# A change to a kernel

A Trainium2 kernel in raw Bass. Each change is traced through the code before it is run; then its result is given, and at the end why.

## The inputs

From the reference program:

~~~python
D_MODEL = 1024
BATCH = 1
SEQ = 512
DEPTH = 1
DEC_BATCH = 8
DEC_SEQ = 1
PAST_LEN = 256
PAGE_SIZE = 128
HEAD_DIM = 64
N_HEADS_A = 8
N_HEADS_B = 8
N_IDX_HEADS = 8
IDX_DIM = 64
TOPK_MAX = 256
D_FF = 4 * D_MODEL
Q_BLOCK = 128
FORGET_BIAS = 2.0
EPS = 1e-6
MASK_VALUE = -1e30
WIDTH_A = N_HEADS_A * HEAD_DIM
WIDTH_B = N_HEADS_B * HEAD_DIM
IN_SIZES = (WIDTH_A, WIDTH_A, WIDTH_A, WIDTH_B, WIDTH_B, WIDTH_B, N_IDX_HEADS * IDX_DIM, IDX_DIM, N_IDX_HEADS, N_HEADS_B, D_MODEL, D_MODEL)
D_IN = 3 * WIDTH_A + 3 * WIDTH_B + N_IDX_HEADS * IDX_DIM + IDX_DIM + N_IDX_HEADS + N_HEADS_B + 2 * D_MODEL
kernel_name = 'hybrid_dsa_fox_decode_step'
~~~

The reference program's inputs, by name, type and shape:

~~~text
x_prompt: float32 [1, 512, 1024]
x_sample: float32 [8, 1, 1024]
cache_k_a: float32 [1, 20, 128, 8, 64]
cache_v_a: float32 [1, 20, 128, 8, 64]
cache_k_idx: float32 [1, 20, 128, 64]
cache_k_b: float32 [1, 20, 128, 8, 64]
cache_v_b: float32 [1, 20, 128, 8, 64]
cache_logf_b: float32 [1, 20, 128, 8]
page_table: int32 [8, 2]
c_prompt: float32 [1, 1024]
c_sample: float32 [8, 1024]
w_ada: float32 [1, 1024, 6144]
b_ada: float32 [1, 6144]
g_norm1: float32 [1, 1024]
w_in: float32 [1, 1024, 5712]
b_forget: float32 [1, 8]
g_qa: float32 [1, 64]
g_ka: float32 [1, 64]
g_qb: float32 [1, 64]
g_kb: float32 [1, 64]
w_o_a: float32 [1, 512, 1024]
w_o_b: float32 [1, 512, 1024]
w_out: float32 [1, 1024, 1024]
g_norm2: float32 [1, 1024]
w_up: float32 [1, 1024, 4096]
w_down: float32 [1, 4096, 1024]
~~~

## The kernel

This version passes the check below. Parts that the changes do not touch are left out, as marked.

~~~python
from contextlib import ExitStack
import numpy as np
import concourse.bass as bass
from concourse import mybir
ALU = mybir.AluOpType
ACT = mybir.ActivationFunctionType
F32 = mybir.dt.float32
F32R = mybir.dt.float32r
I32 = mybir.dt.int32
AX_X = mybir.AxisListType.X
P = 128
DM = 1024
SEQ = 512
NS = 8
T = SEQ + NS
HALF = T // 2
H = 8
HD = 64
NCH = DM // P
# ... lines 20 to 23 left out
L = PAST + 1
TOPK_P = 128
TOPK_S = L // 4
FF = 4 * DM
EPS = 1e-6
# ... lines 29 to 34 left out
N_PAIRS = 8
T_SMALL, T_QI = 0, 1
T_PAIR = T_QI + 4
# ... lines 38 to 40 left out
STREAM = []
# ... lines 42 to 44 left out
N_ADA = sum(kind == "ada" for _, _, kind, _ in STREAM)
T_GATE = T_PAIR + len(STREAM) - 3
T_WO = T_GATE + 2 * NCH
T_ADA = T_WO + NCH
T_OUT = T_ADA + 32 - N_ADA
T_MLP = T_OUT + NCH
# ... lines 51 to 54 left out
SIDE = [(1, 6), (1, 7), (2, 6), (2, 7),
# ... lines 56 to 70 left out
def slot_before(p, s):
    return (p, s - 1) if s else (p - 1, SLOTS - 1)
# ... lines 73 to 76 left out
def dma_count(i):
    if i == T_SMALL:
        return 3
    return 2 if T_WO <= i < T_ADA else 1
# ... lines 81 to 83 left out
            return tile
        n -= count
# ... lines 86 to 92 stand in the diff
    ctx = ExitStack()
    with ctx:
# ... lines 95 to 98 left out
        def sb(name, shape, dt=F32, at=None):
            size = int(np.prod(shape[1:])) * 4
            size += -size % 32
            if at is None:
                at = place["at"]
                place["at"] += size
            return nc.alloc_sbuf_tensor_at(name, list(shape), dt, offset=at), at, at + size
        def new(name, shape, dt=F32):
            return sb(name, shape, dt)[0]
        ident = new("ident", [P, P])
        ones = new("ones", [P, P])
# ... lines 110 to 112 left out
        mod_t = new("mod_t", [P, 48, 9])
        amul = new("amul", [P, NCH, 9])
# ... lines 115 to 120 left out
        stat = new("stat", [P, 40])
# ... lines 122 to 127 left out
        x_t = new("x_t", [P, NCH, T])
# ... lines 129 to 131 left out
        h_hi = new("h_hi", [P, NCH, T], F32R)
        h_lo = new("h_lo", [P, NCH, T], F32R)
# ... lines 134 to 156 left out
        ts_b = new("ts_b", [NS, 4, SEQ])
# ... lines 158 to 163 left out
        col64 = new("col64", [64, 16])
        wbc = new("wbc", [P, NS, H])
        qzs = new("qzs", [P, NS, 4, 2])
        lfp = new("lfp", [P, NPAGE, NS * H])
        srow = new("srow", [NS, L])
        assert place["at"] <= nc.sbuf_usable_end, (place["at"], nc.sbuf_usable_end)
        q_idx = sb("q_idx", [P, H, SEQ], F32, pt_at)[0]
        ki_pg = sb("ki_pg", [P, NS * NPAGE, 2, HD], F32, o_at + 4 * T * 4)[0]
        ki_pt = sb("ki_pt", [P, NS * NPAGE, P], F32, o_at + 12 * T * 4)[0]
        isr, _, iss_at = sb("isr", [P, NS, NPAGE, H], F32, o_at + 4 * T * 4)
        iss = sb("iss", [P, NS, NPAGE], F32, iss_at)[0]
        ts_a, _, kv0_at = sb("ts_a", [NS, 3, SEQ], F32, fbc_at)
        kv0, _, dist_at = sb("kv0", [P, NPAGE, SEQ], F32, kv0_at)
        mod_row2 = sb("mod_row2", [18, 2, 2 * P], F32, kv0_at + 4 * SEQ)[0]
        sqs = sb("sqs", [NS, SEQ], F32, kv0_at)[0]
        dist_s, _, at = sb("dist_s", [NS, L], F32, dist_at)
        assert at <= lg_at
        gate, _, rows_at = sb("gate", [P, 2 * NCH, T], F32, base)
        kv1, _, at = sb("kv1", [P, NPAGE, SEQ], F32, lg_at)
        prod0, _, at = sb("prod0", [P, NPAGE, SEQ], F32, at)
        prod1, _, at = sb("prod1", [P, NPAGE, SEQ], F32, at)
        ptz, _, at = sb("ptz", [P, 2 * NPAGE, 9 * NS * H], F32, at)
        qbc1, _, at = sb("qbc1", [P, SEQ], F32, at)
        lgs, _, at = sb("lgs", [P, 2, NPAGE, NS * H], F32, at)
        assert at <= pt_at + 4 * 4096, (at, pt_at)
        rows_l, _, at = sb("rows_l", [64, 2, L], F32, rows_at)
        rows_f, _, at = sb("rows_f", [64, L], F32, at)
        pself, _, at = sb("pself", [64, 2, H], F32, at)
        qbc0, _, at = sb("qbc0", [P, SEQ], F32, at)
# ... lines 193 to 195 left out
        om, _, at = sb("om", [64, 2, SEQ], F32, kv0_at)
        mix, _, at2 = sb("mix", [P, 2, 3, HALF], F32, at)
        u_hi, _, at2 = sb("u_hi", [P, 16, T], F32R, o_at)
        u_lo, _, at2 = sb("u_lo", [P, 16, T], F32R, at2)
        u_f, _, at2 = sb("u_f", [P, 4, HALF], F32, at2)
        xs8, _, at2 = sb("xs8", [P, 2, NS], F32, at2)
        y_tok, _, at2 = sb("y_tok", [P, QB, DM], F32, at2)
        y_stok, _, at2 = sb("y_stok", [NS, DM], F32, at2)
        assert at2 <= nc.sbuf_usable_end, (at2, nc.sbuf_usable_end)
        x_tok, _, e1 = sb("x_tok", [P, QB, DM], F32, base)
        x_stok, _, e1 = sb("x_stok", [NS, DM], F32, e1)
        cond, _, e1 = sb("cond", [9, DM], F32, e1)
        vec_rows, _, e1 = sb("vec_rows", [64, P], F32, e1)
        sig, _, e1 = sb("sig", [P, NCH * 9], F32, e1)
        nbuf, _, e1 = sb("nbuf", [P, 4, T], F32, e1)
        nrm, _, e1 = sb("nrm", [P, 2, T], F32, e1)
        nsm, _, e1 = sb("nsm", [P, 2, NCH, NS], F32, e1)
        mod_row, _, e1 = sb("mod_row", [9, 2, SEQ], F32, e1)
        cond_t, _, e1 = sb("cond_t", [P, NCH, 9], F32, e1)
        ada, _, e1 = sb("ada", [P, 2, NCH, SEQ], F32, o_at)
        assert e1 <= nc.sbuf_usable_end
        del e1
        zsm, _, e2 = sb("zsm", [P, T], F32, base)
        assert e2 <= base + 4096
        lf, _, e2 = sb("lf", [P, 4, T], F32, fd_at)
        assert e2 <= fd_at + 5 * 4 * SEQ
        bank = [ctx.enter_context(nc.psum_tensor(f"bank{i}", [P, SEQ], F32)) for i in range(8)]
# ... lines 223 to 230 left out
        consts = sem("consts")
# ... lines 232 to 238 left out
        sq_ready = sem("sq_ready")
        sq_used = sem("sq_used")
        ms_ready = sem("ms_ready")
# ... lines 242 to 248 left out
        nf_ready = sem("nf_ready")
        h_hi_ready = sem("h_hi_ready")
        h_lo_ready = sem("h_lo_ready")
        hi_ready = sem("hi_ready")
        lo_ready = sem("lo_ready")
        proj_done = sem("proj_done")
        act_evac = sem("act_evac")
        xs_ready = sem("xs_ready")
        dve_evac = sem("dve_evac")
# ... lines 258 to 287 left out
        side_read = sem("side_read")
# ... lines 289 to 377 left out
        K_BACK = 6
        ADA_TILE_AT = {(p, s): T_PAIR + n for n, (p, s, kind, _) in enumerate(STREAM) if kind == "ada"}
        ADA_SECOND = {at: i for at, i in ADA_TILE_AT.items() if ada_tile(i) % 2}
# ... lines 381 to 384 left out
        def _(sp):
# ... lines 386 to 408 left out
            def load(i):
                if i == T_SMALL:
                    sp.wait_ge(zeroed, 1)
                if i >= RAW:
                    sp.wait_ge(lo_ready, i - RAW + 1)
# ... lines 414 to 434 left out
                sp.dma_start(lfp[:, i % 2, H * (i // 2):H * (i // 2) + H],
                             a["cache_logf_b"][0, bass.ds(pages[i], 1)].rearrange("o p d -> p (o d)")).then_inc(lfp_landed, 16)
# ... lines 437 to 443 stand in the diff
            for p, s in ITERATIONS:
                if s == 0 and p < 4:
# ... lines 446 to 534 left out
        def _(pool):
            steps = [0]
            def link(ins):
                steps[0] += 1
                ins.then_inc(pool_self, 1)
                pool.wait_ge(pool_self, steps[0])
# ... lines 541 to 581 left out
            for p in range(N_PAIRS):
# ... lines 583 to 593 left out
                    power(2 * p + 1)
                if p == 5:
# ... lines 596 to 602 stand in the diff
                sample_power(n)
            pool.wait_ge(o_lo_ready, N_PAIRS)
# ... lines 605 to 612 left out
        def _(pe):
            mm, tr = nc.tensor.matmul, nc.tensor.transpose
            pe.wait_ge(consts, 1)
# ... lines 616 to 621 left out
            for j in range(NCH):
                if j >= 4:
                    pe.wait_ge([xt_act, xt_dve][j % 2], (j - 4) // 2 + 1)
                tr(bank[6][:, 8 * j:8 * j + 8], x_stok[:, j * P:(j + 1) * P], ident[0:NS, 0:NS])
# ... lines 626 to 639 stand in the diff
            for b in range(ADA_BLOCKS + 1):
                if b < ADA_BLOCKS:
# ... lines 642 to 644 left out
                    for k in range(NCH):
                        last = mm(bank[b % 2][0:9, :], cond_t[:, k, :], ada[:, b % 2, k, :], start=k == 0, stop=k == NCH - 1)
# ... lines 647 to 655 left out
            def half_tile(i, half, out, ks=range(NCH), src=(h_hi, h_lo), k0=0, first=True, last=True):
                n0 = half * HALF
                for k in ks:
                    x_h, x_l = src[0][:, k0 + k, n0:n0 + HALF], src[1][:, k0 + k, n0:n0 + HALF]
                    mm(out, w_hi[:, i % SPL, k, :], x_h, start=first and k == ks[0], stop=False)
# ... lines 661 to 666 stand in the diff
                    pe.wait_ge(lo_ready, i + 1)
                b = half + 4 * par(i)
                if ada_tile(i - 1) is not None:
                    pe.wait_ge(act_evac, 2 * i)
                    if half == 1:
                        pe.wait_ge(mod_ready, ADA_BLOCKS + (ada_tile(i - 1) + 1) // 2)
                elif i >= 1:
                    before = i - 1 if par(i - 1) == par(i) else i - 2
                    pe.wait_ge(act_evac, act_evac_value(before, half))
                half_tile(i, half, bank[b][:, 0:HALF]).then_inc(proj_done, 1)
            def evacuated(i):
                return 2 * i if i <= T_WO else 2 * (T_WO + i - T_ADA)
            def ada_product(i, bk):
                n = ada_tile(i)
                pe.wait_ge(hi_ready, i + 1)
                pe.wait_ge(lo_ready, i + 1)
                if n % 2 == 0 and i != T_ADA:
                    pe.wait_ge(act_evac, evacuated(i))
# ... lines 685 to 694 left out
            def ada_turn(i, bk):
                n = ada_tile(i) // 2
                pe.wait_ge(act_evac, evacuated(i + 1))
                pe.wait_ge(mod_ready, ADA_BLOCKS + n)
                for u in range(2):
                    last = tr(bk[:, 18 * u:18 * u + 18], mod_row2[:, n % 2, u * P:(u + 1) * P], ident[0:18, 0:18])
                last.then_inc(mod_turned, 1)
# ... lines 702 to 726 left out
            def to_tokens(p, kd):
                pe.wait_ge(act_evac, act_evac_value(pair_tile(p, kd), 1))
                if kd == 0:
                    if p == 0:
                        pe.wait_ge(smt_ready, 1)
                    else:
                        pe.wait_ge(v_ready, p)
                else:
                    pe.wait_ge(tok_read, 2 * p + kd)
                before = sum(at[0] < p or (kd == 2 and at[0] == p) for at in SIDE)
                if before:
                    pe.wait_ge(side_read, before)
                for t in range(QB):
                    last = tr(bank[2][:, t * P:(t + 1) * P], z[:, kd, t * P:(t + 1) * P], ident[:, :])
                last.then_inc(tok_done, 1)
            def to_features(p, kd):
                pe.wait_ge(tok_read if kd == 0 else tok_ready, 2 * p + 1 if kd == 0 else p + 1)
                if p == 0 and kd == 0:
                    pe.wait_ge(smt_ready, 1)
                if 2 * p + kd >= 1:
                    pe.wait_ge(back_read, 2 * p + kd)
                for t in range(QB):
                    last = tr(bank[3][:, t * P:(t + 1) * P], tok[:, kd, t * P:(t + 1) * P], ident[:, :])
                last.then_inc(back_done, 1)
# ... lines 751 to 756 left out
            def side_step(e):
                p, bk = SIDE[e][0], bank[2 + e % 2]
                if e >= 2:
                    pe.wait_ge(side_read, e - 1)
# ... lines 761 to 770 left out
                elif e == 4:
                    pe.wait_ge(side_read, 4)
                    pe.wait_ge(qzs_ready, 1)
                    for i in range(NS * NPAGE):
                        last = mm(bk[:, H * i:H * i + H], ki_pt[:, i, :], qzs[:, i // 2].rearrange("p c h -> p (c h)"),
                                  start=True, stop=True)
                elif e == 5:
                    pe.wait_ge(is_sum, 1)
# ... lines 779 to 791 stand in the diff
                    pe.wait_ge(sm_ready, 3)
                    for t in range(QB):
                        tr(bank[2][:, t * P:(t + 1) * P], zsm[:, t * P:(t + 1) * P], ident[:, :])
# ... lines 795 to 804 stand in the diff
                        pe.wait_ge(sm_ready, 3)
                    for n in range(3 * s, 3 * s + 3):
# ... lines 807 to 812 left out
                    scores(U)
                if s == 6 and 1 <= p <= N_PAIRS:
# ... lines 815 to 830 stand in the diff
                    side_step(SIDE.index((p, s)))
            def spread_dist():
                pe.wait_ge(dist_ready, 1)
                mm(bank[6][0:64, 0:L], spread[:, :], srow[:, :], start=True, stop=True).then_inc(dist_spread, 1)
            def turn_rows():
                pe.wait_ge(prod_used, 2 * NS)
                pe.wait_ge(side_read, len(SIDE))
# ... lines 838 to 844 left out
                mm(bank[7][0:64, 16:24], spread[:, :], sm_tok_s[:, ROW_FL:ROW_FL + H], start=True, stop=True).then_inc(rows_turned, 1)
# ... lines 846 to 888 left out
            pe.wait_ge(act_evac, act_evac_value(T_WO - 1, 1))
            for i in range(T_WO, T_ADA):
                pe.wait_ge(hi_ready, i + 1)
                pe.wait_ge(lo_ready, i + 1)
                for half in range(2):
                    if i >= T_WO + 2:
                        pe.wait_ge(dve_evac, 2 * (i - 2 - T_WO) + half + 1)
                    b = half + 4 * par(i)
                    half_tile(i, half, bank[b][:, 0:HALF], range(0, 4), (o_hi, o_lo))
                    half_tile(i, half, bank[b + 2][:, 0:HALF], range(4, 8), (o_hi, o_lo)).then_inc(proj_done, 1)
            pe.wait_ge(dve_evac, 2 * (NCH - 1))
            for i in range(T_ADA, T_OUT):
                ada_product(i, bank[4])
                if ada_tile(i) % 2:
                    ada_turn(i, bank[5])
            pe.wait_ge(mf_hi, 2 * NCH)
            pe.wait_ge(mf_lo, 2 * NCH)
            for i in range(T_OUT, T_MLP):
                pe.wait_ge(hi_ready, i + 1)
                pe.wait_ge(lo_ready, i + 1)
                for half in range(2):
                    if i == T_OUT:
# ... lines 911 to 929 stand in the diff
                    for b in range(4):
                        i = T_MLP + 32 * q + 16 + b
                        kg, mb = b % 2, b // 2
                        pe.wait_ge(hi_ready, it * 4 + (i + 1))
                        pe.wait_ge(lo_ready, it * 4 + (i + 1))
                        for half in range(2):
                            if kg == 0:
                                pe.wait_ge(dve_evac, it * 4 + (32 + 16 * q + 2 * (mb - 2) + half + 1))
                            half_tile(i, half, bank[2 + half + 4 * mb][:, 0:HALF], src=(u_hi, u_lo), k0=8 * kg,
                                      first=kg == 0, last=kg == 1).then_inc(proj_done, 1)
            pe.wait_ge(dve_evac, 64)
# ... lines 941 to 948 left out
        def _(act):
            A = nc.scalar.activation
            steps = [0]
            def link(ins):
                steps[0] += 1
                ins.then_inc(act_self, 1)
                act.wait_ge(act_self, steps[0])
            act.wait_ge(vec_done, 1)
            A(vec_t[:, :], bank[7][:, 0:64], ACT.Copy)
            A(sig[:, :], bank[7][:, 64:136], ACT.Sigmoid).then_inc(vec_ready, 1)
# ... lines 959 to 969 stand in the diff
            act.wait_ge(cond_ready, 1)
# ... lines 971 to 977 stand in the diff
            for t in range(ADA_BLOCKS):
                if t >= 2:
# ... lines 980 to 996 stand in the diff
                m, c = pair_mixer(p)
                i = pair_tile(p, kd)
                act.wait_ge(proj_done, 2 * i + half + 1)
                if half == 0:
                    if p >= 1:
                        act.wait_ge(tok_done, 3 * (p - 1) + kd + 1)
                    A(z[:, kd, 0:HALF], bank[0][:, 0:HALF], ACT.Copy).then_inc(act_evac, 1)
                else:
                    A(z[:, kd, HALF:SEQ], bank[1][:, 0:SEQ - HALF], ACT.Copy)
                    A(z_s[:, 12 * m + 4 * kd + c, :], bank[1][:, SEQ - HALF:HALF], ACT.Copy).then_inc(act_evac, 1)
            def store_gate(i, j, half):
                act.wait_ge(proj_done, 2 * i + half + 1)
                if j < 3:
                    act.wait_ge(k_stored, 16 * N_PAIRS)
                A(gate[:, j, half * HALF:(half + 1) * HALF], bank[half + 4 * par(i)][:, 0:HALF], ACT.Copy).then_inc(act_evac, 1)
            def exps(U):
                w = width(U % 4)
                act.wait_ge(lg_ready, U + 1)
                A(lg[:, U % 3, 0:w], lg[:, U % 3, 0:w], ACT.Exp, bias=stat[:, 8 + U % 8:9 + U % 8],
                  accum_out=stat[:, 16 + U % 8:17 + U % 8]).then_inc(e_ready, 1)
# ... lines 1017 to 1023 left out
            def square_tok(p, kd):
                act.wait_ge(tok_done, 3 * p + kd + 1)
                if 2 * p + kd >= 1:
                    act.wait_ge(ms_tok, 2 * p + kd)
                A(sq[:, :], bank[2][:, :], ACT.Square).then_inc(tok_sq, 1)
# ... lines 1029 to 1046 left out
            def round_o(p):
                act.wait_ge(pv_done, 2 * p + 2)
                A(o_hi[:, p, 0:SEQ], bank[7][:, :], ACT.Copy).then_inc(o_hi_ready, 1)
# ... lines 1050 to 1057 left out
            def ada_rows(i, bk):
                n = ada_tile(i) // 2
                act.wait_ge(proj_done, 2 * (i + 1))
                act.wait_ge(mod_turned, ADA_BLOCKS + n - 1)
                A(mod_row2[:, n % 2, :], bk[0:18, 0:2 * P], ACT.Copy).then_inc(act_evac, 4)
            def side_store(e):
                bk = bank[2 + e % 2]
                act.wait_ge(side_done, e + 1)
                if e < 4:
                    ins = A(ki_pt[:, 4 * e:4 * e + 4, :], bk[:, :].rearrange("p (a c) -> p a c", a=4), ACT.Copy)
                elif e == 4:
                    ins = A(isr[:, :, :, :].rearrange("p b g h -> p (b g h)"), bk[:, 0:P], ACT.Relu)
# ... lines 1070 to 1079 stand in the diff
                    lo, hi = half * HALF, min(half * HALF + HALF, SEQ)
                    if i == T_SMALL:
                        A(zsm[:, half * HALF:(half + 1) * HALF], bank[half][:, 0:HALF], ACT.Copy).then_inc(act_evac, 1)
                        continue
                    c = i - T_QI
                    if i == T_QI:
# ... lines 1086 to 1090 left out
                    last.then_inc(act_evac, 1)
                round_w(i + 2)
                if i == 1:
# ... lines 1094 to 1096 left out
                    A(lf[rows, 3, :], lf[rows, 2, :], ACT.Ln, bias=1.0).then_inc(lf_step, 1)
                if i == 3:
                    act.wait_ge(smt_done, 1)
                    A(abias[:, :], bank[2][:, :], ACT.Copy)
                    A(sm_tok_s[:, :], bank[3][0:NS, 0:P], ACT.Copy).then_inc(smt_ready, 1)
            for p, s in ITERATIONS:
                U = SLOTS * (p - 1) + s
                before = slot_before(p, s)
                if before in ADA_SECOND:
                    ada_rows(ADA_SECOND[before], bank[0])
                for i in split_at(p, s):
                    round_w(i)
                if s in HALVES_AT and p <= N_PAIRS:
                    kd, half = divmod(HALVES_AT.index(s), 2)
                    if p < N_PAIRS:
# ... lines 1112 to 1117 stand in the diff
                if 0 <= U < N_UNITS:
                    exps(U)
                if 0 <= U - 2 < N_UNITS:
                    store_pt(U - 2)
                if s == 2 and p >= 2:
                    round_o(p - 2)
# ... lines 1124 to 1133 stand in the diff
                if s == 0 and 1 <= p <= N_PAIRS:
                    store_v(p - 1)
# ... lines 1136 to 1140 left out
            def store_pts():
                act.wait_ge(pts_turned, 1)
                act.wait_ge(s_consts, 3)
                A(ptz[:, :, :].rearrange("p g (b x) -> p g b x", b=NS)[:, :, :, 0:H],
                  bank[6][:, 0:256].rearrange("p (g b h) -> p g b h", g=2 * NPAGE, b=NS), ACT.Copy).then_inc(pts_ready, 1)
                A(s8[:, 6:8, :].rearrange("p a h -> p (a h)"), bank[7][0:NS, 0:16], ACT.Copy).then_inc(pts_ready, 1)
# ... lines 1147 to 1154 left out
            for j in range(2 * NCH):
                if j == 0:
                    act.wait_ge(act_evac, act_evac_value(T_WO - 1, 1))
                A(gate[:, j, :], gate[:, j, :], ACT.Sigmoid).then_inc(gates_ready, 1)
            act.wait_ge(os_done, 2)
            A(o_hi[:, :, SEQ:T], bank[6][:, 256:256 + 8 * NS].rearrange("p (c b) -> p c b", b=NS), ACT.Copy).then_inc(os_hi, 1)
            for i in range(T_WO, T_ADA):
                m = i - T_WO
                round_w(i + 2)
                for half in range(2):
                    act.wait_ge(mf_ready, 2 * m + half + 1)
                    if m == 0 and half == 0:
                        act.wait_ge(proj_done, 2 * T_WO)
                    A(h_hi[:, m, half * HALF:(half + 1) * HALF], mix[:, half, 2, :], ACT.Copy).then_inc(mf_hi, 1)
            for i in range(T_ADA, T_OUT):
                if ada_tile(i) % 2:
# ... lines 1171 to 1179 stand in the diff
                act.wait_ge(proj_done, it * 8 + 2 * (i - SPL + 1))
                A(w_hi[:, i % SPL], raw[:, i % RAW], ACT.Copy).then_inc(hi_ready, 1)
            def up_tile(q, b, it):
                n = 32 * q + 2 * b
                for half in range(2):
                    act.wait_ge(proj_done, it * 8 + (2 * (T_MLP + 32 * q + b) + half + 1))
                    if q or b >= 2:
                        act.wait_ge(u_lo_ready, it * 8 + (n + half - 3))
                    A(u_f[:, 2 * (b % 2) + half, :], bank[half + 4 * ((T_MLP + b) % 2)][:, 0:HALF], ACT.Relu).then_inc(act_evac, 1)
                round_loop(T_MLP + 32 * q + b + 2, it)
                for half in range(2):
                    act.wait_ge(u_sq, it * 8 + (n + half + 1))
                    A(u_hi[:, bass.ds(it * 4 + b, 1), half * HALF:(half + 1) * HALF], u_f[:, 2 * (b % 2) + half:2 * (b % 2) + half + 1, :],
                      ACT.Copy).then_inc(u_hi_ready, 1)
# ... lines 1194 to 1212 left out
            for j in range(0, NCH, 2):
                act.wait_ge(y_done, j + 1)
                A(y_tok[:, :, j * P:(j + 1) * P], bank[j % 4][:, :].rearrange("p (t c) -> p t c", t=QB), ACT.Copy).then_inc(y_act, 1)
            act.wait_ge(y_done, NCH)
            A(y_stok[:, 0:SEQ], bank[4][0:NS, :], ACT.Copy)
            A(y_stok[:, SEQ:DM], bank[5][0:NS, :], ACT.Copy).then_inc(y_act, 1)
        @block.vector
        def _(dve):
            steps = [0]
            def link(ins):
                steps[0] += 1
                ins.then_inc(dve_self, 1)
                dve.wait_ge(dve_self, steps[0])
# ... lines 1226 to 1229 left out
            for j in range(1, NCH, 2):
                dve.wait_ge(xt_done, j + 1)
                dve.tensor_copy(x_t[:, j, 0:SEQ], bank[j % 4][:, :]).then_inc(xt_dve, 1)
# ... lines 1233 to 1240 stand in the diff
                link(dve.tensor_scalar(nbuf[:, 2, :], nbuf[:, 2, :], -0.5, 1.5, ALU.mult, ALU.add))
                link(dve.tensor_tensor(nbuf[:, 1, :], nbuf[:, 1, :], nbuf[:, 2, :], ALU.mult))
            norm_root(0)
            dve.wait_ge(cond_hi, 1)
            dve.tensor_tensor(cond_h[:, :, 9:18], cond_t[:, :, :], cond_h[:, :, 0:9].bitcast(F32), ALU.subtract).then_inc(cond_lo, 1)
            def mod_add(b, block_at, value):
                dve.wait_ge(mod_turned, value)
                dve.tensor_tensor(mod_t[:, block_at, :], bank[2 + b][:, 0:36].rearrange("p (q c) -> p q c", c=9),
                                  vec_t[:, block_at].unsqueeze(2).to_broadcast([P, 4, 9]), ALU.add).then_inc(mod_ready, 1)
            for t in range(ADA_BLOCKS):
                mod_add(t % 2, slice(4 * t, 4 * t + 4), t + 1)
            def mod_pair(i, bk):
                n = ada_tile(i) // 2
                at = slice(4 * ADA_BLOCKS + 2 * n, 4 * ADA_BLOCKS + 2 * n + 2)
                turned = bk[:, 0:36].rearrange("p (u c) -> p u c", u=2)
                dve.wait_ge(mod_turned, ADA_BLOCKS + n + 1)
                link(dve.tensor_tensor(mod_t[:, at, :], turned[:, :, 0:9], vec_t[:, at].unsqueeze(2).to_broadcast([P, 2, 9]), ALU.add))
                dve.tensor_tensor(mod_t[:, at, :], mod_t[:, at, :], turned[:, :, 9:18], ALU.add).then_inc(mod_ready, 1)
            def norm_apply(n):
                shift, scale = 24 * n, 24 * n + 8
                dve.wait_ge(mod_ready, ADA_BLOCKS + 12 * n)
                link(dve.tensor_scalar(amul[:, :, :], mod_t[:, scale:scale + NCH, :], 1.0, None, ALU.add))
# ... lines 1263 to 1290 stand in the diff
                dve.wait_ge(idx_relu, n + 1)
                out = sel[:, sel_at[qb]:sel_at[qb] + w]
                if h == 0:
                    ins = dve.tensor_scalar(out, rbuf[:, n % 2, 0:w], wi_tok[:, qb, h:h + 1], 0.0, ALU.mult, ALU.add)
                else:
                    dve.wait_ge(idx_sum, n)
                    ins = dve.scalar_tensor_tensor(out=out, in0=rbuf[:, n % 2, 0:w], scalar=wi_tok[:, qb, h:h + 1],
                                                   in1=out, op0=ALU.mult, op1=ALU.add)
                ins.then_inc(idx_sum, 1)
# ... lines 1300 to 1367 left out
            def index_sum_s():
# ... lines 1369 to 1371 left out
                dve.tensor_reduce(iss[:, :, :], isr[:, :, :, :], AX_X, ALU.add).then_inc(is_sum, 1)
            def heads(row):
                return row.rearrange("p (g d) -> p g d", d=HD)
            def sample_square(n):
                row = [ts_b, ts_a][n // 2][:, n % 2, :]
                dve.wait_ge(side_read, [7, 8, 11, 12][n])
                if n == 0:
                    dve.wait_ge(lg_ready, 8 * 4)
                link(dve.tensor_tensor(sqs[:, :], row, row, ALU.mult))
                link(dve.tensor_reduce(s8[:, n, :], heads(sqs[:, :]), AX_X, ALU.add))
                dve.tensor_scalar(s8[:, n, :], s8[:, n, :], 1.0 / HD, EPS, ALU.mult, ALU.add).then_inc(ts_ms, 1)
            def sample_norm(n):
                m = n // 2
                dve.wait_ge(ts_rs, n + 1)
                view = heads([ts_b, ts_a][m][:, n % 2, :])
                gain = (gk_row[0:NS, m, :] if n % 2 else gq_row[:, m, :]).unsqueeze(1).to_broadcast([NS, H, HD])
                link(dve.tensor_tensor(view, view, s8[:, 4 + n, :].unsqueeze(2).to_broadcast([NS, H, HD]), ALU.mult))
                dve.tensor_tensor(view, view, gain, ALU.mult).then_inc(ts_norm, 1)
            def own_key(m):
                ts = [ts_b, ts_a][m]
                dve.wait_ge(ts_norm, 2 * m + 2)
# ... lines 1393 to 1399 stand in the diff
                                              op0=ALU.max, op1=ALU.mult))
                link(dve.tensor_reduce(srow[:, PAST:L], s8[:, 11, :], AX_X, ALU.add))
            def top_s(rounds, last):
                for _ in range(rounds):
                    link(dve.max(out=m8[0:NS, :], in_=srow[:, :]))
                    link(dve.match_replace(out=srow[:, :], in_to_replace=m8[0:NS, :], in_values=srow[:, :], imm_value=TAKEN))
                if last:
                    dve.wait_ge(s_consts, 2)
                    link(dve.tensor_scalar(srow[:, :], srow[:, :], TAKEN, 1.0, ALU.is_equal, ALU.subtract))
                    dve.scalar_tensor_tensor(out=srow[:, :], in0=srow[:, :], scalar=-MASK, in1=dist_s[:, :],
                                             op0=ALU.mult, op1=ALU.add).then_inc(dist_ready, 1)
# ... lines 1411 to 1426 stand in the diff
            link(dve.tensor_scalar(lf[rows, 0, :], zsm[rows, :], bforget[rows, 0:1], None, ALU.add))
            link(dve.tensor_scalar(lf[rows, 1, :], lf[rows, 0, :], -1.0, None, ALU.mult))
            dve.tensor_tensor(lf[rows, 1, :], lf[rows, 1, :], lf[rows, 0, :], ALU.max).then_inc(sm_ready, 1)
            rest_w(2)
            rest_w(3)
            dve.wait_ge(lf_step, 1)
            dve.scalar_tensor_tensor(out=zsm[rows, :], in0=lf[rows, 0, :], scalar=0.0, in1=lf[rows, 3, :],
                                     op0=ALU.min, op1=ALU.subtract).then_inc(sm_ready, 2)
            dve.wait_ge(sm_ready, 3)
            link(dve.tensor_scalar(lf[rows, 0, :], zsm[rows, :], -1.0, None, ALU.mult))
            dve.tensor_tensor_scan(lf[rows, 1, 0:SEQ], ones[rows, 0:1].to_broadcast([H, SEQ]), lf[rows, 0, 0:SEQ], 0.0,
                                   ALU.mult, ALU.add).then_inc(negf_ready, 1)
            rest_w(4)
# ... lines 1440 to 1443 left out
            rest_w(5)
            rest_w(6)
# ... lines 1446 to 1454 stand in the diff
                if 1 <= p <= 4 and s == 0:
                    dve.wait_ge(fbc_landed[(p - 1) % 2], 32 * ((p - 1) // 2 + 1))
                    for hh in range(2):
                        link(dve.tensor_tensor(fdiag[:, hh, :].rearrange("p (t c) -> p t c", t=QB),
                                               fbc[:, (p - 1) % 2, hh, :].rearrange("p (t c) -> p t c", t=QB),
                                               cmask[:, :].unsqueeze(1).to_broadcast([P, QB, P]), ALU.add))
# ... lines 1461 to 1466 left out
                for i in split_at(p, s):
                    rest_w(i)
                if p < N_PAIRS:
                    if s in (2, 4):
# ... lines 1471 to 1476 stand in the diff
                if (p, s) in SAMPLE_STEPS:
                    SAMPLE_STEPS[p, s]()
# ... lines 1479 to 1563 left out
            def add_gated(bk, half, m, vec, done):
# ... lines 1565 to 1570 left out
                last = dve.scalar_tensor_tensor(out=xs, in0=bk[:, 0:n].unsqueeze(1), scalar=g[:, 0, 0:1], in1=xs,
                                                op0=ALU.mult, op1=ALU.add)
                if half:
                    dve.wait_ge(xs_ready, done + 1)
                    last = dve.tensor_tensor(x_t[:, m, SEQ:T], x_t[:, m, SEQ:T], xs8[:, 0:1, :], ALU.add)
# ... lines 1576 to 1643 left out
~~~

## The check

Each version is built for the chip and then run in the instruction-level simulator with its race detector on. The run must end, and the outputs must be finite and agree with the reference within bounds. A version can fail by a data race, a semaphore race, a deadlock, NaN or inf, wrong values, a read of memory that it has not written, or a refusal by the build. The simulator fills memory that was never written with NaN and refuses most reads of bytes that still belong to an earlier tile.

## Change 1, to the kernel above

~~~diff
--- before.py
+++ after.py
@@ -86,7 +86,9 @@
 def landed_value(i):
     return 16 * sum(dma_count(j) for j in range(i % RAW, i + 1, RAW))
 def par(i):
-    return 0 if i < T_GATE + 4 else i % 2
+    if i < T_GATE + 4:
+        return int(i == T_QI)
+    return i % 2
 def act_evac_value(i, half):
     return 2 * i + half + 1
 def layer(nc, a):
@@ -437,7 +439,7 @@
             def sample_stores(m):
                 ts = [ts_b, ts_a][m]
                 sp.wait_ge(ts_norm, 2 * m + 2)
-                sp.wait_ge(side_read, [9, 13][m])
+                sp.wait_ge(side_read, [10, 13][m])
                 sp.dma_start(q_d[m], ts[:, 0, :]).then_inc(q_stored, 16)
                 for j, name in ((1, ["k_b_s", "k_a_s"][m]), (2, ["v_b_s", "v_a_s"][m])):
                     sp.dma_start(a[name][0, :, 0].rearrange("b h d -> b (h d)"), ts[:, j, :]).then_inc(stored, 16)
@@ -596,7 +598,7 @@
                     pool.wait_ge(lg_ready, 8 * 4)
                     pool.iota(dist_s[:, :], pattern=[[1, L]], base=-PAST, channel_multiplier=0, allow_small_or_imprecise_dtypes=True)\
                         .then_inc(s_consts, 1)
-                if p == 6:
+                if p == 5:
                     for n in range(2):
                         sample_power(n)
             for n in range(2, 4):
@@ -626,14 +628,15 @@
                 for t in range(QB):
                     last = tr(bank[j % 4][:, t * P:(t + 1) * P], x_tok[:, t, j * P:(j + 1) * P], ident[:, :])
                 last.then_inc(xt_done, 1)
-            def norm_sums(n):
-                pe.wait_ge(consts, 2)
-                for j in range(NCH):
-                    pe.wait_ge(sq_ready, NCH * n + j + 1)
-                    mm(bank[4][:, 0:HALF], ones[:, :], nrm[:, j % 2, 0:HALF], start=j == 0, stop=j == NCH - 1)
-                    mm(bank[5][:, 0:HALF], ones[:, :], nrm[:, j % 2, HALF:T], start=j == 0, stop=j == NCH - 1)\
-                        .then_inc(sq_used, 1)
-            norm_sums(0)
+            def norm_sum(n, j):
+                pe.wait_ge(sq_ready, NCH * n + j + 1)
+                for half in range(2):
+                    last = mm(bank[[4, 2][n] + half][:, 0:HALF], ones[:, :], nrm[:, j % 2, half * HALF:(half + 1) * HALF],
+                              start=j == 0, stop=j == NCH - 1)
+                last.then_inc(sq_used, 1)
+            pe.wait_ge(consts, 2)
+            for j in range(NCH):
+                norm_sum(0, j)
             pe.wait_ge(cond_ready, 1)
             pe.wait_ge(xt_act, 4)
             pe.wait_ge(xt_dve, 5)
@@ -661,6 +664,17 @@
                     mm(out, w_hi[:, i % SPL, k, :], x_l, start=False, stop=False)
                     end = mm(out, w_lo[:, i % SPL, k, :], x_h, start=False, stop=last and k == ks[-1])
                 return end
+            def first_tiles(i, n):
+                pe.wait_ge(hi_ready, i + 2)
+                pe.wait_ge(lo_ready, i + 2)
+                pe.wait_ge(h_lo_ready, (NCH + 1) * n + 1)
+                for k in range(NCH):
+                    pe.wait_ge(h_lo_ready, (NCH + 1) * n + k + 2)
+                    for tile_ in (i, i + 1):
+                        for half in range(2):
+                            last = half_tile(tile_, half, bank[half + 4 * par(tile_)][:, 0:HALF], ks=[k], first=k == 0, last=k == NCH - 1)
+                            if k == NCH - 1:
+                                last.then_inc(proj_done, 1)
             def project(i, half):
                 if half == 0:
                     pe.wait_ge(hi_ready, i + 1)
@@ -779,13 +793,12 @@
                     for pg in range(NPAGE):
                         last = tr(bk[0:NS, pg * P:(pg + 1) * P], iss[:, :, pg], ident[:, :])
                 else:
-                    z0 = [0, 4, 8, 24, 12, 16, 20][e - 6]
+                    z0 = [0, 4, 24, 8, 12, 16, 20][e - 6]
                     for c in range(4):
                         last = tr(bk[0:NS, c * P:(c + 1) * P], z_s[:, z0 + c, :], ident[:, :])
                 last.then_inc(side_done, 1)
-            pe.wait_ge(h_hi_ready, NCH + 1)
-            pe.wait_ge(h_lo_ready, NCH + 1)
-            for i in range(T_PAIR):
+            first_tiles(0, 0)
+            for i in range(2, T_PAIR):
                 project(i, 0)
                 project(i, 1)
                 if i == 2:
@@ -795,10 +808,18 @@
                     tr(bank[3][0:NS, 0:P], zsm[:, SEQ:T], ident[:, :]).then_inc(smt_done, 1)
             for p, s in ITERATIONS:
                 U = SLOTS * (p - 1) + s
-                if slot_before(p, s) in ADA_SECOND:
-                    ada_turn(ADA_SECOND[slot_before(p, s)], bank[1])
                 if s in HALVES_AT and p <= N_PAIRS:
                     project(pair_tile(p, HALVES_AT.index(s) // 2), HALVES_AT.index(s) % 2)
+                if p < N_PAIRS:
+                    if s == 2:
+                        to_tokens(p, 0)
+                    if s == 4:
+                        to_tokens(p, 1)
+                        to_features(p, 0)
+                    if s == K_BACK:
+                        to_features(p, 1)
+                if s == 0 and 1 <= p <= N_PAIRS:
+                    to_tokens(p - 1, 2)
                 if p == 0:
                     if s == 0:
                         pe.wait_ge(act_evac, act_evac_value(T_PAIR - 1, 1))
@@ -815,16 +836,8 @@
                     values(p - 1, 0)
                 if s == 2 and p >= 2:
                     values(p - 2, 1)
-                if p < N_PAIRS:
-                    if s == 2:
-                        to_tokens(p, 0)
-                    if s == 4:
-                        to_tokens(p, 1)
-                        to_features(p, 0)
-                    if s == K_BACK:
-                        to_features(p, 1)
-                if s == 0 and 1 <= p <= N_PAIRS:
-                    to_tokens(p - 1, 2)
+                if slot_before(p, s) in ADA_SECOND:
+                    ada_turn(ADA_SECOND[slot_before(p, s)], bank[1])
                 if (p, s) in ADA_TILE_AT:
                     ada_product(ADA_TILE_AT[p, s], bank[0])
                 if (p, s) in SIDE:
@@ -911,19 +924,23 @@
                         pe.wait_ge(mod_ready, ADA_BLOCKS + 16)
                     pe.wait_ge(dve_evac, 2 * (NCH + i - T_OUT - 2) + half + 1)
                     half_tile(i, half, bank[half + 4 * par(i)][:, 0:HALF]).then_inc(proj_done, 1)
-            pe.wait_ge(dve_evac, 4 * NCH)
-            norm_sums(1)
-            pe.wait_ge(h_hi_ready, 2 * (NCH + 1))
-            pe.wait_ge(h_lo_ready, 2 * (NCH + 1))
+                if i > T_OUT:
+                    norm_sum(1, i - T_OUT - 1)
+            norm_sum(1, NCH - 1)
+            def up_tile(q, b, it):
+                i = T_MLP + 32 * q + b
+                pe.wait_ge(hi_ready, it * 4 + (i + 1))
+                pe.wait_ge(lo_ready, it * 4 + (i + 1))
+                for half in range(2):
+                    pe.wait_ge(act_evac, it * 8 + (2 * (T_WO + T_OUT - T_ADA) + 32 * q + 2 * (b - 2) + half + 1))
+                    half_tile(i, half, bank[half + 4 * (i % 2)][:, 0:HALF]).then_inc(proj_done, 1)
+            first_tiles(T_MLP, 1)
+            up_tile(0, 2, 0)
+            up_tile(0, 3, 0)
             for q in range(2):
-                with pe.Fori(0, 4) as it:
+                with pe.Fori(0 if q else 1, 4) as it:
                     for b in range(4):
-                        i = T_MLP + 32 * q + b
-                        pe.wait_ge(hi_ready, it * 4 + (i + 1))
-                        pe.wait_ge(lo_ready, it * 4 + (i + 1))
-                        for half in range(2):
-                            pe.wait_ge(act_evac, it * 8 + (2 * (T_WO + T_OUT - T_ADA) + 32 * q + 2 * (b - 2) + half + 1))
-                            half_tile(i, half, bank[half + 4 * (i % 2)][:, 0:HALF]).then_inc(proj_done, 1)
+                        up_tile(q, b, it)
                 pe.wait_ge(u_hi_ready, 32 * (q + 1))
                 pe.wait_ge(u_lo_ready, 32 * (q + 1))
                 with pe.Fori(0, 4) as it:
@@ -959,11 +976,12 @@
             for j in range(0, NCH, 2):
                 act.wait_ge(xt_done, j + 1)
                 A(x_t[:, j, 0:SEQ], bank[j % 4][:, :], ACT.Copy).then_inc(xt_act, 1)
-            def norm_act(n):
-                for j in range(NCH):
-                    if j >= 2 or n >= 1:
-                        act.wait_ge(sq_used, NCH * n + j - 1)
-                    A(nrm[:, j % 2, :], x_t[:, j, :], ACT.Square).then_inc(sq_ready, 1)
+            def square(n, j):
+                if j >= 2 or n >= 1:
+                    act.wait_ge(sq_used, NCH * n + j - 1)
+                A(nrm[:, j % 2, :], x_t[:, j, :], ACT.Square).then_inc(sq_ready, 1)
+            def inverse_root(n):
+                A(stat[0:1, 39:40], ones[0:1, 0:1], ACT.Ln)
                 act.wait_ge(ms_ready, n + 1)
                 link(A(nbuf[:, 1, :], nbuf[:, 0, :], ACT.Ln))
                 A(nbuf[:, 1, :], nbuf[:, 1, :], ACT.Exp, scale=-0.5).then_inc(rs_ready, 1)
@@ -971,7 +989,10 @@
             A(cond_h[:, :, 0:9], cond_t[:, :, :], ACT.Copy).then_inc(cond_hi, 1)
             act.wait_ge(xt_act, 4)
             act.wait_ge(xt_dve, 5)
-            norm_act(0)
+            for j in range(NCH):
+                square(0, j)
+            act.wait_ge(consts, 2)
+            inverse_root(0)
             def mod_rows(b, value):
                 act.wait_ge(mod_done, value)
                 A(mod_row[:, b, :], bank[b][0:9, :], ACT.Copy).then_inc(mod_row_ready, 1)
@@ -980,17 +1001,19 @@
                     act.wait_ge(mod_turned, t - 1)
                 mod_rows(t % 2, t + 1)
             def round_h(n):
+                act.wait_ge(nf_ready, (NCH + 1) * n + 1)
+                A(h_hi[:, :, SEQ:T], nsm[:, 0], ACT.Copy).then_inc(h_hi_ready, 1)
                 for j in range(NCH):
-                    act.wait_ge(nf_ready, (NCH + 1) * n + j + 1)
+                    act.wait_ge(nf_ready, (NCH + 1) * n + j + 2)
                     A(h_hi[:, j, 0:SEQ], nrm[:, j % 2, 0:SEQ], ACT.Copy).then_inc(h_hi_ready, 1)
-                act.wait_ge(nf_ready, (NCH + 1) * (n + 1))
-                A(h_hi[:, :, SEQ:T], nsm[:, 0], ACT.Copy).then_inc(h_hi_ready, 1)
-            round_h(0)
             def round_w(i):
                 act.wait_ge(raw_landed[i % RAW], landed_value(i))
                 if i >= SPL:
                     act.wait_ge(proj_done, 2 * (i - SPL + 1))
                 A(w_hi[:, i % SPL], raw[:, i % RAW], ACT.Copy).then_inc(hi_ready, 1)
+            round_w(0)
+            round_w(1)
+            round_h(0)
             def keep_samples(i, b, chunk):
                 A(z_s[:, chunk, :], bank[b][:, HALF - NS:HALF], ACT.Copy)
             def store_z(p, kd, half):
@@ -1070,10 +1093,8 @@
                 elif e == 5:
                     ins = A(srow[:, 0:PAST], bk[0:NS, 0:PAST], ACT.Copy)
                 else:
-                    ins = A(ts_b[:, e - 6, :] if e < 10 else ts_a[:, e - 10, :], bk[0:NS, :], ACT.Copy)
+                    ins = A(ts_b[:, [0, 1, 3, 2][e - 6], :] if e < 10 else ts_a[:, e - 10, :], bk[0:NS, :], ACT.Copy)
                 ins.then_inc(side_read, 1)
-            round_w(0)
-            round_w(1)
             for i in range(T_PAIR):
                 for half in range(2):
                     act.wait_ge(proj_done, 2 * i + half + 1)
@@ -1112,6 +1133,8 @@
                         store_z(p, kd, half)
                     else:
                         store_gate(pair_tile(p, kd), kd, half)
+                if p < N_PAIRS and s in (2, 4):
+                    square_tok(p, s // 2 - 1)
                 if p == 0:
                     for n in range(3 * s, 3 * s + 3):
                         relu_scores(n)
@@ -1124,10 +1147,7 @@
                 if before in SIDE:
                     side_store(SIDE.index(before))
                 if p < N_PAIRS:
-                    if s == 2:
-                        square_tok(p, 0)
                     if s == 4:
-                        square_tok(p, 1)
                         store_back(p, 0)
                     if s == K_BACK:
                         store_back(p, 1)
@@ -1171,9 +1191,13 @@
                     ada_rows(i, bank[4])
                 round_w(i + 2)
             for i in range(T_OUT, T_MLP):
+                if i > T_OUT:
+                    act.wait_ge(dve_evac, 2 * (NCH + i - T_OUT))
+                    square(1, i - T_OUT - 1)
                 round_w(i + 2)
             act.wait_ge(dve_evac, 4 * NCH)
-            norm_act(1)
+            square(1, NCH - 1)
+            inverse_root(1)
             round_h(1)
             def round_loop(i, it):
                 act.wait_ge(raw_landed[i % RAW], it * 16 + landed_value(i))
@@ -1233,8 +1257,8 @@
             dve.tensor_copy(x_t[:, :, SEQ:T], bank[6][:, 0:64].rearrange("p (j c) -> p j c", c=NS)).then_inc(xt_dve, 1)
             def norm_root(n):
                 dve.wait_ge(sq_used, NCH * (n + 1))
-                dve.tensor_scalar(nbuf[:, 0, 0:HALF], bank[4][:, 0:HALF], 1.0 / DM, EPS, ALU.mult, ALU.add)
-                dve.tensor_scalar(nbuf[:, 0, HALF:T], bank[5][:, 0:HALF], 1.0 / DM, EPS, ALU.mult, ALU.add).then_inc(ms_ready, 1)
+                dve.tensor_scalar(nbuf[:, 0, 0:HALF], bank[[4, 2][n]][:, 0:HALF], 1.0 / DM, EPS, ALU.mult, ALU.add)
+                dve.tensor_scalar(nbuf[:, 0, HALF:T], bank[[5, 3][n]][:, 0:HALF], 1.0 / DM, EPS, ALU.mult, ALU.add).then_inc(ms_ready, 1)
                 dve.wait_ge(rs_ready, n + 1)
                 link(dve.tensor_tensor(nbuf[:, 2, :], nbuf[:, 0, :], nbuf[:, 1, :], ALU.mult))
                 link(dve.tensor_tensor(nbuf[:, 2, :], nbuf[:, 2, :], nbuf[:, 1, :], ALU.mult))
@@ -1263,28 +1287,31 @@
                 link(dve.tensor_tensor(amul[:, :, :], amul[:, :, :],
                                        vec_t[:, 48 + 8 * n:56 + 8 * n].unsqueeze(2).to_broadcast([P, NCH, 9]), ALU.mult))
                 def rest(j):
-                    dve.wait_ge(h_hi_ready, (NCH + 1) * n + j + 1)
+                    dve.wait_ge(h_hi_ready, (NCH + 1) * n + j + 2)
                     dve.tensor_tensor(h_lo[:, j, 0:SEQ], nrm[:, j % 2, 0:SEQ], h_hi[:, j, 0:SEQ].bitcast(F32),
                                       ALU.subtract).then_inc(h_lo_ready, 1)
-                for j in range(NCH):
-                    if j >= 2:
-                        dve.wait_ge(h_lo_ready, (NCH + 1) * n + j - 1)
-                    link(dve.tensor_tensor(nrm[:, j % 2, :], x_t[:, j, :], nbuf[:, 1, :], ALU.mult))
-                    dve.tensor_scalar(nrm[:, j % 2, 0:SEQ], nrm[:, j % 2, 0:SEQ], amul[:, j, 0:1],
-                                      mod_t[:, shift + j, 0:1], ALU.mult, ALU.add).then_inc(nf_ready, 1)
-                    if j >= 1:
-                        rest(j - 1)
-                rest(NCH - 1)
                 link(dve.tensor_tensor(nsm[:, 0], x_t[:, :, SEQ:T], nbuf[:, 1, SEQ:T].unsqueeze(1).to_broadcast([P, NCH, NS]), ALU.mult))
                 link(dve.tensor_tensor(nsm[:, 0], nsm[:, 0], amul[:, :, 1:9], ALU.mult))
                 dve.tensor_tensor(nsm[:, 0], nsm[:, 0], mod_t[:, shift:shift + NCH, 1:9], ALU.add).then_inc(nf_ready, 1)
-                dve.wait_ge(nf_ready, (NCH + 1) * (n + 1))
-                dve.wait_ge(h_hi_ready, (NCH + 1) * (n + 1))
-                dve.tensor_tensor(h_lo[:, :, SEQ:T], nsm[:, 0], h_hi[:, :, SEQ:T].bitcast(F32), ALU.subtract).then_inc(h_lo_ready, 1)
-            norm_apply(0)
+                dve.wait_ge(nf_ready, (NCH + 1) * n + 1)
+                for j in range(NCH):
+                    if j >= 2:
+                        dve.wait_ge(h_lo_ready, (NCH + 1) * n + j)
+                    link(dve.tensor_tensor(nrm[:, j % 2, 0:SEQ], x_t[:, j, 0:SEQ], nbuf[:, 1, 0:SEQ], ALU.mult))
+                    dve.tensor_scalar(nrm[:, j % 2, 0:SEQ], nrm[:, j % 2, 0:SEQ], amul[:, j, 0:1],
+                                      mod_t[:, shift + j, 0:1], ALU.mult, ALU.add).then_inc(nf_ready, 1)
+                    if j == 0:
+                        dve.wait_ge(h_hi_ready, (NCH + 1) * n + 1)
+                        dve.tensor_tensor(h_lo[:, :, SEQ:T], nsm[:, 0], h_hi[:, :, SEQ:T].bitcast(F32), ALU.subtract).then_inc(h_lo_ready, 1)
+                    else:
+                        rest(j - 1)
+                rest(NCH - 1)
             def rest_w(i):
                 dve.wait_ge(hi_ready, i + 1)
                 dve.tensor_tensor(w_lo[:, i % SPL], raw[:, i % RAW], w_hi[:, i % SPL].bitcast(F32), ALU.subtract).then_inc(lo_ready, 1)
+            rest_w(0)
+            rest_w(1)
+            norm_apply(0)
             def index_sum(n):
                 qb, h = 1 + n // H, n % H
                 w = width(qb)
@@ -1393,7 +1420,7 @@
                 link(dve.tensor_tensor(sqs[:, :], ts[:, 0, :], ts[:, 1, :], ALU.mult))
                 link(dve.tensor_reduce(s8[:, 9 + m, :], heads(sqs[:, :]), AX_X, ALU.add))
             def own_index():
-                dve.wait_ge(side_read, 10)
+                dve.wait_ge(side_read, 9)
                 link(dve.tensor_tensor(heads(sqs[:, :]), heads(ts_b[:, 3, :]), sm_tok_s[:, 0:HD].unsqueeze(1).to_broadcast([NS, H, HD]), ALU.mult))
                 link(dve.tensor_reduce(s8[:, 11, :], heads(sqs[:, :]), AX_X, ALU.add))
                 link(dve.scalar_tensor_tensor(out=s8[:, 11, :], in0=s8[:, 11, :], scalar=0.0, in1=s8[:, 8, :],
@@ -1411,16 +1438,14 @@
             SAMPLE_STEPS = {
                 (1, 6): padded_queries,
                 (4, 0): index_sum_s,
-                (6, 5): lambda: sample_square(0), (6, 6): lambda: sample_norm(0),
-                (6, 7): lambda: sample_square(1), (7, 0): lambda: sample_norm(1),
-                (7, 1): lambda: own_key(0), (7, 2): own_index,
-                (7, 3): lambda: top_s(TOPK_S // 16, False), (7, 5): lambda: top_s(TOPK_S // 16, True),
+                (5, 7): lambda: sample_square(0), (6, 0): lambda: sample_norm(0),
+                (6, 1): lambda: sample_square(1), (6, 2): lambda: sample_norm(1),
+                (6, 3): lambda: own_key(0), (7, 0): own_index,
+                **{(7, s): lambda: top_s(1, False) for s in range(1, 8)}, (8, 0): lambda: top_s(1, True),
                 (8, 3): lambda: sample_square(2), (8, 4): lambda: sample_norm(2),
                 (8, 5): lambda: sample_square(3), (8, 6): lambda: sample_norm(3), (8, 7): lambda: own_key(1),
             }
             rows = slice(ROW_FL, ROW_FL + H)
-            rest_w(0)
-            rest_w(1)
             dve.wait_ge(act_evac, 2)
             dve.tensor_copy(ki2[0:64, :], zsm[0:64, 0:SEQ])
             dve.tensor_copy(ki2[64:128, :], zsm[0:64, 0:SEQ])
@@ -1446,9 +1471,6 @@
             rounds = 0
             for p, s in ITERATIONS:
                 U = SLOTS * (p - 1) + s
-                before = slot_before(p, s)
-                if before in ADA_SECOND:
-                    mod_pair(ADA_SECOND[before], bank[1])
                 if p == 0:
                     for n in range(3 * s, 3 * s + 3):
                         index_sum(n)
@@ -1471,6 +1493,8 @@
                         mean_squares(p, s // 2 - 1)
                     if s in (3, 5):
                         normalize(p, s // 2 - 1)
+                if slot_before(p, s) in ADA_SECOND:
+                    mod_pair(ADA_SECOND[slot_before(p, s)], bank[1])
                 while 0 <= U and rounds < min(48, (U + 1) * 48 // 32):
                     top_round(rounds)
                     rounds += 1
~~~

### Trace

1. The diff, in order.
 - `par`: tile T_QI (1) goes to banks 4/5 instead of 0/1.
 - `sample_stores`: `side_read` 9 becomes 10 for m=0.
 - Pool: `sample_power(0)`, `sample_power(1)` move from p=6 to p=5.
 - PE: `norm_sum(n, j)`, with banks 4/5 for n=0 and 2/3 for n=1; semaphores `sq_ready`, `sq_used`.
 - PE: new `first_tiles`, k-outer over two tiles and four banks.
 - Side steps 8 and 9 swap z_s chunks 8 and 24.
 - PE loop: `to_tokens` and `to_features` move to just after `project`; `ada_turn` moves later.
 - PE tail: norm sums interleave with the T_OUT tiles; `up_tile`; the first Fori trip is peeled.
 - ACT: `square`, `inverse_root` with a dummy Ln on `stat[0:1, 39:40]`; `round_h` takes the samples first; `round_w(0/1)` goes earlier; `side_store` swaps rows 2/3; `square_tok` moves before `exps`.
 - DVE: `norm_root` banks, `norm_apply` order, `rest_w(0/1)` earlier, `own_index` wait 10 to 9, new `SAMPLE_STEPS`, `mod_pair` later.

2. Side swap. e=6,7,8,9 now read z_s at 0, 4, 24, 8 and write ts_b rows 0, 1, 3, 2. `own_index` reads `ts_b[:, 3, :]`, written by e=8, so `side_read` 9 covers it. `sample_stores(0)` reads rows 0, 1 and 2; row 2 comes from e=9, so 10 is the right count. Both close.

3. Top-k rounds. L=257, TOPK_S=64, TOPK_S//16=4. The old code ran 4+4=8 rounds. The new code runs (7,1) to (7,7), seven rounds, plus (8,0), one round: 8. `last=True` is only at (8,0). Closes.

4. Pool order. DVE calls `sample_square(0)` at (5,7) and `sample_square(1)` at (6,1). Pool runs them after power(11) and before power(12), whose mean squares come at (6,2). The order agrees. `lg_ready` 32 is unit 31, and (5,7) is U=39, so it was met earlier. `sqs` spans fbc_at+6144 to +8192, and `mod_row2` starts at +8192, so they are disjoint. The slots of SIDE[6] to SIDE[8] are left out.

5. `norm_apply`. nf_ready per n: samples 1, then chunk j gives j+2. `round_h` waits the same numbers. h_lo: samples 1, `rest(j)` gives j+2. Reusing nrm slot j%2 at j=2 waits for h_lo_ready 2, which is `rest(0)`. At j=7 it waits for 7, which is `rest(5)`. `first_tiles` at k waits k+2, so h_lo[k] exists; at k=7 it waits 9. Closes.

6. `first_tiles(0, 0)` uses banks 0, 1, 4, 5. Do old readers remain? The nf chunks follow `mod_ready`, and that follows DVE's reading of the norm sums in banks 4/5 and ACT's copies of banks 0/1 through `mod_turned`. `start` is set only at k=0 on each bank, so no other open group shares a zero region. `project(2)`: par(2)=0 and par(1)=1, so before=0, the last user of bank 0. `project(3)`: before=2. Which bank ACT reads for T_QI is on left-out lines.

7. Norm 1. Sums go to banks 2/3, while the T_OUT tiles use 0/1 and 4/5, so they are disjoint. `square(1, j)` waits dve_evac 2·(NCH+j+1), the end of tile j. PE has issued tile j+1 before `norm_sum(1, j)`, and ACT rounds ahead by two, so no wait circle shows. `first_tiles(T_MLP, 1)` follows the whole norm, which waits for dve_evac 4·NCH, so banks 0, 1, 4, 5 are drained. Peeled `up_tile(0, 2, 0)` waits for the evacuation of b=0; Fori(1, 4) then continues at it=1. Closes.

8. The PE loop move. Old order: project, scores(U), values, `to_tokens`. New order: project, `to_tokens`, then scores(U). `to_tokens(p-1, 2)` at s=0 has `before = sum(at[0] < p or (kd == 2 and at[0] == p) for at in SIDE)` and then `pe.wait_ge(side_read, before)`. Who raises `side_read`, and when?
 Take slot (2,0). The call is `to_tokens(1, 2)`. SIDE begins (1,6), (1,7), (2,6), (2,7). Entries with at[0]==1 number two and none shows below 1, so PE waits for side_read >= 2.
 side_step(1) ran on PE at (1,7). Its ACT store is `if before in SIDE: side_store(SIDE.index(before))`, with before = slot_before(2,0) = (1, SLOTS-1) = (1,7). SLOTS=8 follows from the step tables and `8 * 4`. So side_store(1) belongs to ACT's slot (2,0).

9. What stands ahead of side_store(1) on ACT in slot (2,0)? `if 0 <= U < N_UNITS: exps(U)`, where U = 8·(2-1)+0 = 8. `exps(8)` begins `act.wait_ge(lg_ready, U + 1)`, that is lg_ready >= 9. The side store comes after that, after `store_pt(6)`. The diff leaves this ACT order alone; it lifts only `square_tok`, which runs at s=2 and 4.
 lg_ready 9 belongs to unit 8: the count of 32 for four pairs of eight units fixes one increment per unit. Its logits come from `scores(8)`, which PE issues in slot (2,0) at `scores(U)`. The DVE lines that raise lg_ready are left out, but logits for unit 8 cannot precede its scores.

10. The circle: PE stands in `to_tokens(1, 2)` waiting for side_read 2. ACT stands in `exps(8)` waiting for lg_ready 9. DVE needs `scores(8)`, which is behind PE's wait. Could side_read 2 come from elsewhere? The only printed increment is the end of `side_store`, one per e, and e=1 is the second. Could ACT pass it? The Trainium skill's PSUM page describes ScalarE's queue as strict FIFO, so side_store(1) cannot overtake `exps(8)`. PE's semaphore wait likewise precedes the later matmuls in its stream. In the old order scores(8) was issued first, exps(8) ran, side_store(1) followed and the wait was met.

11. Remaining moves. At s=2 and s=4, `to_tokens(p, 0/1)` counts only sides of earlier pairs, all stored by (p,0), so those are harmless. `square_tok` before `exps` needs tok_done, now issued before scores: consistent. `mod_pair` and `ada_turn` move later together.

12. Weighing. Every other printed count closes. The riskiest access is the moved `to_tokens(p-1, 2)`. At (2,0) it closes a three-engine circle independent of timing. No race is visible ahead of it. The forecast is a hang at the start of pair 2, with the unseen DVE logits lines as the main residual doubt.

Verdict before the run: it deadlocks (chance of passing: 7 in 100).

### Result

The version deadlocked.

~~~text
DeadlockException: Deadlock detected!
simulate(): machine quiescent with 29 timeline(s) still parked — deadlock:
  core 0 I-1237: parked on SemWait { wait: SyncWait { sync_type: semaphore, id: 139, ant_name: Some("ms_tok"), wait_mode: sem_ge_imm, wait_value: Some(5), wait_reg: None }, receive_overhead_ns: 8 }
  core 0 I-2251: parked on SemWait { wait: SyncWait { sync_type: semaphore, id: 167, ant_name: Some("side_read"), wait_mode: sem_ge_imm, wait_value: Some(2), wait_reg: None }, receive_overhead_ns: 29 }
  core 0 I-552: parked on SemWait { wait: SyncWait { sync_type: semaphore, id: 132, ant_name: Some("lo_ready"), wait_mode: sem_ge_imm, wait_value: Some(15), wait_reg: None }, receive_overhead_ns: 0 }
  core 0 I-7611: parked on SemWait { wait: SyncWait { sync_type: semaphore, id: 147, ant_name: Some("lg_ready"), wait_mode: sem_ge_imm, wait_value: Some(9), wait_reg: None }, receive_overhead_ns: 8 }
[cut]
~~~

## Why change 1 failed

Another version passed the same check. Against the failing version:

~~~diff
--- before.py
+++ after.py
@@ -168,6 +168,7 @@
         qzs = new("qzs", [P, NS, 4, 2])
         lfp = new("lfp", [P, NPAGE, NS * H])
         srow = new("srow", [NS, L])
+        xs8 = new("xs8", [P, 1, NS])
         assert place["at"] <= nc.sbuf_usable_end, (place["at"], nc.sbuf_usable_end)
         q_idx = sb("q_idx", [P, H, SEQ], F32, pt_at)[0]
         ki_pg = sb("ki_pg", [P, NS * NPAGE, 2, HD], F32, o_at + 4 * T * 4)[0]
@@ -200,7 +201,6 @@
         u_hi, _, at2 = sb("u_hi", [P, 16, T], F32R, o_at)
         u_lo, _, at2 = sb("u_lo", [P, 16, T], F32R, at2)
         u_f, _, at2 = sb("u_f", [P, 4, HALF], F32, at2)
-        xs8, _, at2 = sb("xs8", [P, 2, NS], F32, at2)
         y_tok, _, at2 = sb("y_tok", [P, QB, DM], F32, at2)
         y_stok, _, at2 = sb("y_stok", [NS, DM], F32, at2)
         assert at2 <= nc.sbuf_usable_end, (at2, nc.sbuf_usable_end)
@@ -1125,6 +1125,8 @@
                 before = slot_before(p, s)
                 if before in ADA_SECOND:
                     ada_rows(ADA_SECOND[before], bank[0])
+                if before in SIDE:
+                    side_store(SIDE.index(before))
                 for i in split_at(p, s):
                     round_w(i)
                 if s in HALVES_AT and p <= N_PAIRS:
@@ -1144,8 +1146,6 @@
                     store_pt(U - 2)
                 if s == 2 and p >= 2:
                     round_o(p - 2)
-                if before in SIDE:
-                    side_store(SIDE.index(before))
                 if p < N_PAIRS:
                     if s == 4:
                         store_back(p, 0)
~~~

The cause is the move of `to_tokens(p - 1, 2)` ahead of `scores(U)` on PE.

In slot (2,0) the call is `to_tokens(1, 2)`. Entries (1,6) and (1,7) of `SIDE` make `before` 2, so PE parks on `side_read` 2, as I-2251 shows. That second increment is `side_store(1)`. ACT reaches it in slot (2,0) only after `exps(U)`. There U = 8, and `act.wait_ge(lg_ready, U + 1)` asks for 9, which matches I-7611. Logits of unit 8 need `scores(8)`, which stands behind PE's wait. The other two printed waits, `ms_tok` 5 and `lo_ready` 15, are likely downstream.

Before the change, PE issued `scores(8)` first, so `exps(8)` could finish and `side_store(1)` followed.

The repair puts `if before in SIDE:` and `side_store(SIDE.index(before))` ahead of `round_w`, `store_z` and `exps`, and deletes the later copy. The store itself waits only for `side_done`, raised on PE at (1,7), and `exps(8)` no longer stands in front of it. This cures the circle. The passing version also takes `xs8` out of the overlay after `u_f` and gives it storage of its own, with shape `[P, 1, NS]`. That difference plays no part in the circle.

The deciding rule comes from the code: each engine's stream runs its waits in order, and each wait's increment lies behind another's wait. The Trainium skill's page on hangs lists an unsatisfiable set of semaphore waits as a cause, so a chip would be harmed too (not run).

The trace in hindsight. Step 10 decided it, resting on the counts of steps 8 and 9: `side_read` 2 and `lg_ready` 9 are exactly the values printed. The result settles the residual doubt of step 12 about the unseen DVE lines that raise `lg_ready`: the ninth increment did not arrive before `scores(8)`. Steps 4 and 6 left matters open because `SIDE` beyond its first four entries and ACT's bank for T_QI are left out. The passing version keeps the printed code of both, which answers them for the simulator only. No second fault was named. The run does not show whether the move of `xs8` was needed. Step 7 compared only banks and counts for the interleaved norm. It did not ask whether `nrm`, which `square(1, j)` now writes while later T_OUT tiles are still being added, shares SBUF bytes with `xs8`. The bases of those overlays are left out, so the printed code does not settle it.

To carry over. When a block holding a semaphore wait moves ahead of other work on one engine, find the instruction that raises that semaphore and read every wait in front of it on its own engine. If one needs the work just overtaken, the circle is closed.
